# A change to a kernel

A Trainium2 kernel in Tile. Each change is traced through the code before it is run; then its result is given, and at the end why.

## The inputs

From the reference program:

~~~python
D_MODEL = 1024
BATCH = 1
SEQ = 512
DEPTH = 1
LRU_WIDTH = 1024
LRU_BLOCKS = 16
LRU_BLOCK_W = LRU_WIDTH // LRU_BLOCKS
CONV_WIDTH = 4
LRU_C = 8.0
HEAD_DIM = 64
N_Q_HEADS = 16
N_KV_HEADS = 4
Q_PER_KV = N_Q_HEADS // N_KV_HEADS
ATTN_WIDTH = N_Q_HEADS * HEAD_DIM
KV_WIDTH = N_KV_HEADS * HEAD_DIM
WINDOW = 128
BLOCK = 128
ROPE_THETA = 10000.0
D_FF = 2816
MACARON_SCALE = 0.5
NORM_EPS = 1e-6
MASK_VALUE = -1e30
IN_WIDTH = 2 * LRU_WIDTH + ATTN_WIDTH + 2 * KV_WIDTH + 2 * D_MODEL
IN_SPLITS = (
    LRU_WIDTH,
    2 * LRU_WIDTH,
    2 * LRU_WIDTH + ATTN_WIDTH,
    2 * LRU_WIDTH + ATTN_WIDTH + KV_WIDTH,
    2 * LRU_WIDTH + ATTN_WIDTH + 2 * KV_WIDTH,
    2 * LRU_WIDTH + ATTN_WIDTH + 2 * KV_WIDTH + D_MODEL,
)
kernel_name = "hybrid_rglru_swa_sink_macaron_block"
_drawn_inputs = setup_inputs
def setup_inputs(seed: int = 0) -> dict:
    key = jax.random.key(seed)
    ks = jax.random.split(key, 24)
    def nrm(k, shape, scale):
        return jax.random.normal(k, shape, jnp.float32) * scale
    def gain(k, shape):
        return 1.0 + 0.05 * jax.random.normal(k, shape, jnp.float32)
    u = jax.random.uniform(ks[13], (DEPTH, LRU_WIDTH), jnp.float32, minval=0.9, maxval=0.999)
    a0 = u ** (1.0 / LRU_C)
    lam = jnp.log(a0) - jnp.log1p(-a0)
    return {
        "x": nrm(ks[0], (BATCH, SEQ, D_MODEL), 1.0),
        "ffn1_pre_g": gain(ks[1], (DEPTH, D_MODEL)),
        "ffn1_w_gu": nrm(ks[2], (DEPTH, D_MODEL, 2 * D_FF), D_MODEL ** -0.5),
        "ffn1_w_down": nrm(ks[3], (DEPTH, D_FF, D_MODEL), D_FF ** -0.5),
        "ffn1_post_g": gain(ks[4], (DEPTH, D_MODEL)),
        "mix_pre_g": gain(ks[5], (DEPTH, D_MODEL)),
        "w_in": nrm(ks[6], (DEPTH, D_MODEL, IN_WIDTH), D_MODEL ** -0.5),
        "conv_w": nrm(ks[7], (DEPTH, CONV_WIDTH, LRU_WIDTH), CONV_WIDTH ** -0.5),
        "conv_b": nrm(ks[8], (DEPTH, LRU_WIDTH), 0.01),
        "lru_w_a": nrm(ks[9], (DEPTH, LRU_BLOCKS, LRU_BLOCK_W, LRU_BLOCK_W), LRU_BLOCK_W ** -0.5),
        "lru_b_a": nrm(ks[10], (DEPTH, LRU_WIDTH), 0.01),
        "lru_w_x": nrm(ks[11], (DEPTH, LRU_BLOCKS, LRU_BLOCK_W, LRU_BLOCK_W), LRU_BLOCK_W ** -0.5),
        "lru_b_x": nrm(ks[12], (DEPTH, LRU_WIDTH), 0.01),
        "lru_lambda": lam,
        "attn_sinks": nrm(ks[14], (DEPTH, N_Q_HEADS), 0.5),
        "w_proj_lru": nrm(ks[15], (DEPTH, LRU_WIDTH, D_MODEL), LRU_WIDTH ** -0.5),
        "w_proj_attn": nrm(ks[16], (DEPTH, ATTN_WIDTH, D_MODEL), ATTN_WIDTH ** -0.5),
        "w_out": nrm(ks[17], (DEPTH, D_MODEL, D_MODEL), D_MODEL ** -0.5),
        "mix_post_g": gain(ks[18], (DEPTH, D_MODEL)),
        "ffn2_pre_g": gain(ks[19], (DEPTH, D_MODEL)),
        "ffn2_w_gu": nrm(ks[20], (DEPTH, D_MODEL, 2 * D_FF), D_MODEL ** -0.5),
        "ffn2_w_down": nrm(ks[21], (DEPTH, D_FF, D_MODEL), D_FF ** -0.5),
        "ffn2_post_g": gain(ks[22], (DEPTH, D_MODEL)),
    }
def setup_inputs(seed=0):
    import zlib
    import numpy as np
    out = dict(_drawn_inputs(seed))
    spreads = {}
    factors = {'lru_b_a': 32.715, 'lru_b_x': 22.541, 'attn_sinks': 4.726, 'ffn2_post_g': 3.575}
    for name, (base, spread) in spreads.items():
        noise = np.random.default_rng([zlib.crc32(name.encode()), seed]).standard_normal(out[name].shape)
        drawn = base * np.exp(spread * noise) if base else spread * noise
        out[name] = __import__('jax').numpy.asarray(drawn.astype(out[name].dtype))
    for name, factor in factors.items():
        out[name] = (out[name] * factor).astype(out[name].dtype)
    return out
~~~

## The kernel

This version passes the check below.

~~~python
from contextlib import ExitStack
import concourse.bass as bass
import concourse.tile as tile
from concourse import mybir
from concourse.masks import make_identity
from concourse._compat import with_exitstack
F32 = mybir.dt.float32
F32R = mybir.dt.float32r
AF = mybir.ActivationFunctionType
ALU = mybir.AluOpType
AX = mybir.AxisListType
PSUM = bass.MemoryType.PSUM
DRAM = bass.MemoryType.DRAM
P = 128
Y0, Y1 = 2, 1
T = 512
NT = T // P
D = 1024
KD = D // P
FF = 2816
KF = FF // P
EPS = 1e-6
NH = 16
NKV = 4
HD = 64
SQRT_2_PI = 0.7978845608028654
GELU_C = 0.044715
@with_exitstack
def hybrid_block_kernel(ctx, tc, x, gains, gu1, dn1, w_x, w_gate, w_qkv, w_gl, w_ga, w_pl, w_pa,
                        w_o, gu2, dn2, vecs, bd, sinks, rope, mask, out):
    nc = tc.nc
    V, A, G, PE, SP = nc.vector, nc.scalar, nc.gpsimd, nc.tensor, nc.sync
    const = ctx.enter_context(tc.tile_pool(name="const", bufs=1))
    upool = ctx.enter_context(tc.tile_pool(name="upool", bufs=1))
    big = ctx.enter_context(tc.tile_pool(name="big", bufs=15))
    rawp = ctx.enter_context(tc.tile_pool(name="rawp", bufs=3))
    t4p = ctx.enter_context(tc.tile_pool(name="t4p", bufs=5))
    t2p = ctx.enter_context(tc.tile_pool(name="t2p", bufs=10))
    small = ctx.enter_context(tc.tile_pool(name="small", bufs=8))
    psum = ctx.enter_context(tc.tile_pool(name="psum", bufs=8, space=PSUM))
    dram = ctx.enter_context(tc.tile_pool(name="dram", bufs=1, space=DRAM))
    def bank(name):
        return psum.tile([P, 512], F32, name=name, tag="bank")
    def t4(name, dtype=F32):
        return t4p.tile([P, 1024], dtype, name=name, tag="t4")
    def t2(name, dtype=F32):
        return t2p.tile([P, 512], dtype, name=name, tag="t2")
    def b8(name, shape, dtype=F32):
        return big.tile(shape, dtype, name=name, tag="b8")
    def sm(name, n=1):
        return small.tile([P, n], F32, name=name, tag=f"sm{n}")
    worder = []
    for gu, dn in ((gu1, dn1), (gu2, dn2)):
        worder += [gu[j, i] for j in range(KF) for i in range(2)]
        worder += [dn[c] for c in range(KF)]
        if gu is gu1:
            worder += [w_x[c] for c in range(4)] + [w_qkv[0, i] for i in range(4)]
            worder += [w_x[c] for c in range(4, 8)] + [w_qkv[1, i] for i in range(4)]
            worder += [w_gate[c] for c in range(8)] + [w_qkv[2, i] for i in range(4)]
            worder += [w[c] for c in range(8) for w in (w_gl, w_pl)]
            worder += [w[c] for c in range(8) for w in (w_ga, w_pa)]
            worder += [w_o[c] for c in range(8)]
    AHEAD = 2
    RAHEAD = 3
    raws = []
    wready = []
    wdma = []
    wpos = [0]
    def wload(upto):
        while len(raws) < min(upto, len(worder)):
            n = len(raws)
            raw = rawp.tile([P, 1024], F32, name=f"wraw{n}", tag="wraw")
            wdma.append(SP.dma_start(raw, worder[n]))
            raws.append(raw)
    def wsplit(upto):
        while len(wready) < min(upto, len(worder)):
            n = len(wready)
            w = b8(f"w{n}", [P, 2, 1024], F32R)
            A.copy(w[:, 0, :], raws[n])
            V.tensor_tensor(out=w[:, 1, :], in0=raws[n], in1=w[:, 0, :].bitcast(F32), op=ALU.subtract)
            wready.append((w[:, 0, :], w[:, 1, :]))
            wload(n + 1 + RAHEAD)
    def wget():
        i = wpos[0]
        wpos[0] += 1
        wsplit(i + 1 + AHEAD)
        return wready[i]
    live = []
    def start(gen):
        n = next(gen, None)
        if n is not None:
            live.append([gen, n])
    def tick():
        for item in list(live):
            item[1] -= 1
            if item[1] <= 0:
                n = next(item[0], None)
                if n is None:
                    live.remove(item)
                else:
                    item[1] = n
    def mm3(o, ah, al, bh, bl, start, stop):
        PE.matmul(o, lhsT=ah, rhs=bh, start=start, stop=False)
        PE.matmul(o, lhsT=ah, rhs=bl, start=False, stop=False)
        PE.matmul(o, lhsT=al, rhs=bh, start=False, stop=stop)
    def gain_pair(i, n, name):
        t = b8(name, [P, 2, D])
        for j in range(n):
            (SP if name == "g_pre1" else A).dma_start(t[:, j, :], gains[i + j].partition_broadcast(P))
        return t[:, 0, :], t[:, 1, :]
    xv = x.rearrange("(t p) d -> t p d", p=P)
    ov = out.rearrange("(t p) d -> t p d", p=P)
    xin = []
    for t in range(NT):
        xt = b8(f"x_{t}", [P, 2, D])
        SP.dma_start(xt[:, 0, :], xv[t])
        xin.append(xt)
        if t == 0:
            g_pre = gain_pair(0, 1, "g_pre1")[0]
        if t >= 1:
            wload(t)
    ident = const.tile([P, P], F32, name="ident")
    make_identity(nc, ident)
    mhalf = const.tile([P, 1], F32, name="mhalf")
    G.memset(mhalf, -0.5)
    def rstd(ms, name):
        r = sm(name)
        G.tensor_tensor(out=r, in0=ms, in1=mhalf, op=ALU.pow)
        return r
    def new_u(name):
        uh = upool.tile([P, KD, T], F32R, name=f"{name}h", tag="uh")
        ul = upool.tile([P, KD, T], F32R, name=f"{name}l", tag="ul")
        return uh, ul
    def normalise(h, un, t, g, name):
        ms = sm(f"{name}ms{t}")
        A.activation(un, h, AF.Square, scale=1.0 / 32.0, accum_out=ms)
        me = sm(f"{name}me{t}")
        V.tensor_scalar_add(me, ms, EPS)
        r = rstd(me, f"{name}r{t}")
        V.scalar_tensor_tensor(out=un, in0=h, scalar=r, in1=g, op0=ALU.mult, op1=ALU.mult)
        return un
    def to_features(un, t, u, name):
        uh, ul = u
        for half in range(2):
            b = bank(f"{name}tp{t}{half}")
            for i in range(4):
                k = 4 * half + i
                PE.transpose(out=b[:, i * P:(i + 1) * P], in_=un[:, k * P:(k + 1) * P], identity=ident)
            bv = b.rearrange("p (k t) -> p k t", k=4)
            sl = (slice(None), slice(4 * half, 4 * half + 4), slice(t * P, (t + 1) * P))
            A.copy(uh[sl], bv)
            V.tensor_tensor(out=ul[sl], in0=bv, in1=uh[sl].bitcast(F32), op=ALU.subtract)
    def post_norm(banks, t, g, rh, scale, name, dst=None):
        ms2 = sm(f"{name}ps{t}", 2)
        res, h = rh[:, 0, :], rh[:, 1, :]
        for i in range(2):
            A.activation(h[:, i * 512:(i + 1) * 512], banks[i], AF.Square, scale=1.0 / 32.0,
                         accum_out=ms2[:, i:i + 1])
        me = sm(f"{name}pe{t}")
        V.tensor_scalar(out=me, in0=ms2[:, 0:1], scalar1=ms2[:, 1:2], scalar2=EPS, op0=ALU.add, op1=ALU.add)
        r = rstd(me, f"{name}pr{t}")
        for i in range(2):
            sl = slice(i * 512, (i + 1) * 512)
            V.scalar_tensor_tensor(out=h[:, sl], in0=banks[i], scalar=r, in1=g[:, sl], op0=ALU.mult, op1=ALU.mult)
            if dst is not None:
                V.scalar_tensor_tensor(out=h[:, sl], in0=h[:, sl], scalar=scale, in1=res[:, sl],
                                       op0=ALU.mult, op1=ALU.add)
                (SP if i == 0 else A).dma_start(dst[:, sl], h[:, sl])
        if dst is None:
            V.scalar_tensor_tensor(out=h, in0=h, scalar=scale, in1=res, op0=ALU.mult, op1=ALU.add)
        return h
    def feat_chunk(b, w, u, tok):
        wh, wl = w
        for k in range(KD):
            ks = slice(k * P, (k + 1) * P)
            mm3(b[:, tok], wh[:, ks], wl[:, ks], u[0][:, k, tok], u[1][:, k, tok], k == 0, k == KD - 1)
    ALL = slice(0, T)
    HALVES = (slice(0, T // 2), slice(T // 2, T))
    def first_four(u, name, done):
        first = []
        for i in range(4):
            first.append((wget(), bank(f"{name}{i}")))
        for tok in HALVES:
            for i, (w, b) in enumerate(first):
                feat_chunk(b, w, u, tok)
                tick()
                if tok is HALVES[1]:
                    done(i, b)
    def split_chunk(p, ph, pl, i):
        A.copy(ph[:, i, :], p[:, i, :])
        V.tensor_tensor(out=pl[:, i, :], in0=p[:, i, :], in1=ph[:, i, :].bitcast(F32), op=ALU.subtract)
    def gate_up(u, name):
        ps = []
        sp = []
        def split(c):
            if c % 4 == 0:
                sp.append((b8(f"{name}ph{c // 4}", [P, 4, T], F32R), b8(f"{name}pl{c // 4}", [P, 4, T], F32R)))
            split_chunk(ps[c // 4], *sp[-1], c % 4)
        def chunk(c):
            if c + 2 < KF and c >= 2:
                split(c + 2)
            return sp[c // 4]
        def tail(j, bg, bu):
            if j % 4 == 0:
                ps.append(b8(f"{name}p{j // 4}", [P, 4, T]))
            s = t2(f"{name}s{j}")
            A.activation(s, bg, AF.Tanh, scale=0.5)
            V.scalar_tensor_tensor(out=s, in0=s, scalar=1.0, in1=bg, op0=ALU.add, op1=ALU.mult)
            V.scalar_tensor_tensor(out=ps[-1][:, j % 4, :], in0=s, scalar=0.5, in1=bu, op0=ALU.mult, op1=ALU.mult)
        bs = []
        def done(i, b):
            bs.append(b)
            if i % 2 == 1:
                tail(i // 2, bs[i - 1], b)
        first_four(u, f"{name}f", done)
        for j in range(2, KF):
            bb = []
            for i in range(2):
                w = wget()
                b = bank(f"{name}g{j}{i}")
                feat_chunk(b, w, u, ALL)
                tick()
                bb.append(b)
            tail(j, *bb)
            if j >= KF - 4:
                split(j - KF + 4)
        return chunk
    def token_out(chunk, n, epilogue, name, TAIL=5):
        banks = {}
        def block(t, c, w, half):
            ph, pl = chunks[c]
            ts_ = slice(t * P, (t + 1) * P)
            if (t, half) not in banks:
                banks[t, half] = bank(f"{name}o{t}{half}")
            ns = slice(half * 512, (half + 1) * 512)
            mm3(banks[t, half], ph[:, c % 4, ts_], pl[:, c % 4, ts_], w[0][:, ns], w[1][:, ns], c == 0, c == n - 1)
        chunks = {}
        tail = []
        for c in range(n):
            w = wget()
            chunks[c] = chunk(c)
            if c < n - TAIL:
                for t in range(NT):
                    for half in range(2):
                        block(t, c, w, half)
                tick()
            else:
                tail.append((c, w))
        for t in range(NT):
            for half in range(2):
                for c, w in tail:
                    block(t, c, w, half)
            start(epilogue(t, (banks[t, 0], banks[t, 1])))
            tick()
    def boundary(src, dst, g_post, g_pre, u, scale, name):
        rhs = []
        def residual():
            t = len(rhs)
            if t < NT:
                rh = b8(f"{name}rh{t}", [P, 2, D])
                A.dma_start(rh[:, 0, :], src[t])
                rhs.append(rh)
        residual()
        residual()
        def epilogue(t, banks):
            residual()
            h = post_norm(banks, t, g_post, rhs[t], scale, f"{name}q", dst[t] if g_pre is None else None)
            if g_pre is None:
                return
            un = normalise(h, t4(f"{name}un{t}"), t, g_pre, f"{name}n")
            A.dma_start(dst[t], h)
            yield 3
            to_features(un, t, u, f"{name}n")
        return epilogue
    u1 = new_u("u1")
    def first_norm(t):
        un = normalise(xin[t][:, 0, :], xin[t][:, 1, :], t, g_pre, "n1")
        if t >= 2:
            yield t - 1
        to_features(un, t, u1, "n1")
    for t in range(NT):
        start(first_norm(t))
        if t < 2:
            wsplit(t + 1)
    chunk1 = gate_up(u1, "f1")
    g_post, g_pre = gain_pair(1, 2, "g_b1")
    u2 = new_u("u2")
    hs = [dram.tile([P, D], F32, name=f"h_spill{t}") for t in range(NT)]
    token_out(chunk1, KF, boundary(xv, hs, g_post, g_pre, u2, 0.5, "b1"), "f1")
    vec = const.tile([P, 8, KD], F32, name="vec")
    sink = const.tile([P, NH], F32, name="sink")
    cs = const.tile([P, 2, NT, HD // 2], F32, name="cs")
    msk = const.tile([P, 2 * P], F32, name="msk")
    with tc.issue_after(wdma[2 * KF].ins):
        SP.dma_start(vec, vecs)
        SP.dma_start(sink, sinks.partition_broadcast(P))
        SP.dma_start(cs, rope)
        SP.dma_start(msk, mask)
    hb = const.tile([P, 2, KD], F32, name="hb")
    V.tensor_scalar_mul(hb, vec[:, 5:7, :], 0.5)
    lam = vec[:, 7, :]
    sp = const.tile([P, KD], F32, name="sp")
    z = const.tile([P, KD], F32, name="z")
    q2 = const.tile([P, KD], F32, name="q2")
    A.activation(z, lam, AF.Abs)
    A.activation(z, z, AF.Exp, scale=-1.0)
    V.tensor_scalar_add(q2, z, 2.0)
    V.reciprocal(q2, q2)
    V.tensor_tensor(out=z, in0=z, in1=q2, op=ALU.mult)
    V.tensor_tensor(out=q2, in0=z, in1=z, op=ALU.mult)
    V.tensor_scalar_mul(sp, q2, 1.0 / 17.0)
    for d in range(15, 1, -2):
        V.scalar_tensor_tensor(out=sp, in0=sp, scalar=1.0 / d, in1=q2, op0=ALU.add, op1=ALU.mult)
    V.scalar_tensor_tensor(out=sp, in0=sp, scalar=1.0, in1=z, op0=ALU.add, op1=ALU.mult)
    V.tensor_scalar(out=z, in0=lam, scalar1=-1.0, scalar2=0.0, op0=ALU.mult, op1=ALU.max)
    V.scalar_tensor_tensor(out=sp, in0=sp, scalar=2.0, in1=z, op0=ALU.mult, op1=ALU.add)
    nsp = const.tile([P, KD], F32, name="nsp")
    V.tensor_scalar_mul(nsp, sp, -4.0)
    bdt = []
    for i in range(2):
        raw = t4(f"bdraw{i}")
        A.dma_start(raw, bd[i])
        t = b8(f"bd{i}", [P, 2, D], F32R)
        A.copy(t[:, 0, :], raw)
        V.tensor_tensor(out=t[:, 1, :], in0=raw, in1=t[:, 0, :].bitcast(F32), op=ALU.subtract)
        bdt.append(t)
    def lru_chunk(c, b, a4, m4, bx4, last):
        i = c % 4
        xc = t2(f"xc{c}")
        A.activation(xc, b, AF.Identity, scale=vec[:, 3, c:c + 1], bias=vec[:, 4, c:c + 1])
        for s in range(1, 4):
            V.scalar_tensor_tensor(out=xc[:, s:], in0=b[:, :T - s], scalar=vec[:, 3 - s, c:c + 1], in1=xc[:, s:],
                                   op0=ALU.mult, op1=ALU.add)
        xh, xl = t2(f"xch{c}", F32R), t2(f"xcl{c}", F32R)
        A.copy(xh, xc)
        V.tensor_tensor(out=xl, in0=xc, in1=xh.bitcast(F32), op=ALU.subtract)
        yield Y1 if c >= 4 else Y0
        cb = slice(c * P, (c + 1) * P)
        br, bi = bank(f"r{c}"), bank(f"i{c}")
        mm3(br, bdt[0][:, 0, cb], bdt[0][:, 1, cb], xh, xl, True, True)
        mm3(bi, bdt[1][:, 0, cb], bdt[1][:, 1, cb], xh, xl, True, True)
        tr = t2(f"tr{c}")
        A.activation(tr, br, AF.Tanh, scale=0.5, bias=hb[:, 0, c:c + 1])
        ti = bx4[:, i, :]
        A.activation(ti, bi, AF.Tanh, scale=0.5, bias=hb[:, 1, c:c + 1])
        V.scalar_tensor_tensor(out=ti, in0=ti, scalar=1.0, in1=xc, op0=ALU.add, op1=ALU.mult)
        A.activation(a4[:, i, :], tr, AF.Exp, scale=nsp[:, c:c + 1], bias=nsp[:, c:c + 1])
        A.activation(tr, tr, AF.Tanh, scale=nsp[:, c:c + 1], bias=nsp[:, c:c + 1])
        A.activation(m4[:, i, :], a4[:, i, :], AF.Square)
        V.scalar_tensor_tensor(out=m4[:, i, :], in0=m4[:, i, :], scalar=1.0, in1=tr, op0=ALU.add, op1=ALU.mult)
        if not last:
            return
        yield 1
        V.tensor_scalar_min(m4, m4, 0.0)
        A.activation(m4, m4, AF.Sqrt, scale=-0.25)
        for i in range(4):
            yield 1
            V.tensor_tensor(out=bx4[:, i, :], in0=bx4[:, i, :], in1=m4[:, i, :], op=ALU.mult)
            V.tensor_tensor_scan(out=m4[:, i, :], data0=a4[:, i, :], data1=bx4[:, i, :], initial=0.0,
                                 op0=ALU.mult, op1=ALU.add)
    hl = []
    def x_group(gi):
        a4, m4, bx4 = (b8(f"{n}{gi}", [P, 4, T]) for n in ("la", "lm", "lb"))
        hl.append(m4)
        cr = range(4 * gi, 4 * gi + 4)
        if gi == 0:
            first_four(u2, "x", lambda c, b: start(lru_chunk(c, b, a4, m4, bx4, c == cr[-1])))
        else:
            for c in cr:
                w = wget()
                b = bank(f"x{c}")
                feat_chunk(b, w, u2, ALL)
                tick()
                start(lru_chunk(c, b, a4, m4, bx4, c == cr[-1]))
    def qkv_group(gi, unit=lambda i: None):
        bs = [bank(f"qkv{gi}_{t}") for t in range(NT)]
        for kk in range(4):
            wh, wl = wget()
            for t in range(NT):
                for k2 in range(2):
                    k = 2 * kk + k2
                    ns = slice(k2 * 512, (k2 + 1) * 512)
                    ts_ = slice(t * P, (t + 1) * P)
                    mm3(bs[t], u2[0][:, k, ts_], u2[1][:, k, ts_], wh[:, ns], wl[:, ns], k == 0, k == KD - 1)
            tick()
            unit(kk)
        return bs
    def rotate(b, n, t, name):
        zv = b[:, :n * HD].rearrange("p (h e) -> p h e", e=HD // 2)
        sh = [P, 2 * n, HD // 2]
        za, zb = t2(f"{name}a"), t2(f"{name}b")
        av = za[:, :n * HD].rearrange("p (h e) -> p h e", e=HD // 2)
        bv = zb[:, :n * HD].rearrange("p (h e) -> p h e", e=HD // 2)
        V.tensor_tensor(out=av, in0=zv, in1=cs[:, 0, t:t + 1, :].broadcast_to(sh), op=ALU.mult)
        V.tensor_tensor(out=bv, in0=zv, in1=cs[:, 1, t:t + 1, :].broadcast_to(sh), op=ALU.mult)
        a5 = av.rearrange("p (h two) e -> p h two e", two=2)
        b5 = bv.rearrange("p (h two) e -> p h two e", two=2)
        G.tensor_tensor(out=a5[:, :, 0, :], in0=a5[:, :, 0, :], in1=b5[:, :, 1, :], op=ALU.subtract)
        G.tensor_tensor(out=a5[:, :, 1, :], in0=a5[:, :, 1, :], in1=b5[:, :, 0, :], op=ALU.add)
        return za[:, :n * HD].rearrange("p (h e) -> p h e", e=HD)
    def kv_tile(b, t, kp, vt):
        ko = rotate(b, NKV, t, f"ko{t}")
        ks = t4(f"ks{t}", F32R).rearrange("p (s g u e) -> p s g u e", s=2, g=NKV, u=2)
        kb = ko.rearrange("p g (u e) -> p g u e", u=1).broadcast_to([P, NKV, 2, HD])
        A.copy(ks[:, 0], kb)
        V.tensor_tensor(out=ks[:, 1], in0=kb, in1=ks[:, 0].bitcast(F32), op=ALU.subtract)
        vv = b[:, NKV * HD:].rearrange("p (g e) -> p g e", e=HD)
        A.copy(vt[:, t, :, 0, :], vv)
        V.tensor_tensor(out=vt[:, t, :, 1, :], in0=vv, in1=vt[:, t, :, 0, :].bitcast(F32), op=ALU.subtract)
        yield 1 + t
        for s in range(2):
            b = bank(f"kt{t}{s}")
            for g in range(NKV):
                PE.transpose(out=b[:, g * P:(g + 1) * P],
                             in_=ks[:, s, g].rearrange("p u e -> p (u e)").bitcast(F32), identity=ident)
            for i in range(2):
                bv = b[:, 2 * i * P:(2 * i + 2) * P].rearrange("p (g k) -> p g k", g=2)
                if s == 0:
                    A.copy(kp[i][:, s, t], bv)
                else:
                    V.tensor_copy(kp[i][:, s, t], bv)
    def q_tile(b, t, gi, qt):
        qo = rotate(b, 8, t, f"qo{gi}{t}")
        qs = t4(f"qs{gi}{t}", F32R).rearrange("p (h s e) -> p h s e", h=8, s=2)
        A.copy(qs[:, :, 0, :], qo)
        V.tensor_tensor(out=qs[:, :, 1, :], in0=qo, in1=qs[:, :, 0, :].bitcast(F32), op=ALU.subtract)
        yield 1 + t
        for half in range(2):
            b = bank(f"qtp{gi}{t}{half}")
            for i in range(4):
                PE.transpose(out=b[:, i * P:(i + 1) * P],
                             in_=qs[:, 4 * half + i].rearrange("p s e -> p (s e)").bitcast(F32), identity=ident)
            bv = b.rearrange("p (h k) -> p h k", h=4)
            dst = qt[t // 2][:, t % 2, 4 * half:4 * half + 4, :]
            if half == 0:
                A.copy(dst, bv)
            else:
                V.tensor_copy(dst, bv)
    def attend(g, n, qt, kp, vt, y):
        nm = f"at{g}{n}"
        nk = 1 if n == 0 else 2
        W = nk * P
        tiles = slice(n - nk + 1, n + 1)
        s = t4(f"{nm}s")[:, :4 * W].rearrange("p (h w) -> p h w", h=4)
        mk = msk[:, 2 * P - W:].rearrange("p (o w) -> p o w", o=1).broadcast_to([P, 2, W])
        for half in range(2):
            b = bank(f"{nm}b{half}")
            for i in range(2):
                q = qt[n // 2][:, n % 2, (g % 2) * 4 + 2 * half + i, :]
                o = b[:, i * W:(i + 1) * W].rearrange("p (a k) -> p a k", a=nk)
                for sgn in range(2):
                    PE.matmul(o, lhsT=q, rhs=kp[g // 2][:, sgn, tiles, g % 2, :], start=sgn == 0, stop=sgn == 1)
            V.scalar_tensor_tensor(out=s[:, 2 * half:2 * half + 2, :],
                                   in0=b[:, :2 * W].rearrange("p (h w) -> p h w", h=2), scalar=HD ** -0.5, in1=mk,
                                   op0=ALU.mult, op1=ALU.add)
        sk = sink[:, 4 * g:4 * g + 4]
        mx = sm(f"{nm}m", 4)
        V.reduce_max(mx, s, axis=AX.X)
        V.tensor_tensor(out=mx, in0=mx, in1=sk, op=ALU.max)
        es = sm(f"{nm}e", 4)
        V.tensor_tensor(out=es, in0=sk, in1=mx, op=ALU.subtract)
        V.tensor_scalar_mul(mx, mx, -1.0)
        ss = sm(f"{nm}ss", 4)
        for j in range(4):
            A.activation(s[:, j, :], s[:, j, :], AF.Exp, bias=mx[:, j:j + 1], accum_out=ss[:, j:j + 1])
        A.activation(es, es, AF.Exp)
        V.tensor_tensor(out=ss, in0=ss, in1=es, op=ALU.add)
        V.reciprocal(ss, ss)
        G.tensor_tensor(out=s, in0=s, in1=ss.rearrange("p (h o) -> p h o", o=1).broadcast_to([P, 4, W]), op=ALU.mult)
        yield 2
        pt = []
        for kb in range(nk):
            b = bank(f"{nm}t{kb}")
            for j in range(4):
                PE.transpose(out=b[:, j * P:(j + 1) * P], in_=s[:, j, kb * P:(kb + 1) * P], identity=ident)
            ph, pl = t2(f"{nm}ph{kb}", F32R), t2(f"{nm}pl{kb}", F32R)
            A.copy(ph, b)
            V.tensor_tensor(out=pl, in0=b, in1=ph.bitcast(F32), op=ALU.subtract)
            pt.append((ph, pl))
        yield 1
        o = bank(f"{nm}o")
        for kb in range(nk):
            v = vt[:, n - nk + 1 + kb, g].rearrange("p s e -> p (s e)")
            for i in range(2):
                PE.matmul(o, lhsT=v, rhs=pt[kb][i], start=kb + i == 0, stop=kb + i == nk)
        r = g % 2
        own, oth = slice(HD * r, HD * r + HD), slice(HD * (1 - r), HD * (1 - r) + HD)
        tmp = t2(f"{nm}c")
        A.copy(tmp[own, :], o[oth, :])
        V.tensor_tensor(out=y[own, :, n * P:(n + 1) * P], in0=o[own, :].rearrange("p (h q) -> p h q", h=4),
                        in1=tmp[own, :].rearrange("p (h q) -> p h q", h=4), op=ALU.add)
    yl = []
    def gate_chunk(c):
        w = wget()
        b = bank(f"gt{c}")
        feat_chunk(b, w, u2, ALL)
        if c % 4 == 0:
            yl.append((b8(f"ylh{c}", [P, 4, T], F32R), b8(f"yll{c}", [P, 4, T], F32R)))
        p = t2(f"gp{c}")
        A.activation(p, b, AF.Square)
        V.scalar_tensor_tensor(out=p, in0=p, scalar=1.0 / GELU_C, in1=b, op0=ALU.add, op1=ALU.mult)
        A.activation(p, p, AF.Tanh, scale=SQRT_2_PI * GELU_C)
        V.scalar_tensor_tensor(out=p, in0=p, scalar=1.0, in1=b, op0=ALU.add, op1=ALU.mult)
        V.scalar_tensor_tensor(out=p, in0=p, scalar=0.5, in1=hl[c // 4][:, c % 4, :], op0=ALU.mult, op1=ALU.mult)
        yh, yo = yl[-1]
        A.copy(yh[:, c % 4, :], p)
        V.tensor_tensor(out=yo[:, c % 4, :], in0=p, in1=yh[:, c % 4, :].bitcast(F32), op=ALU.subtract)
        tick()
    def sig_gate(c, src, name):
        w = wget()
        b = bank(f"{name}g{c}")
        feat_chunk(b, w, u2, ALL)
        s = t2(f"{name}s{c}")
        A.activation(s, b, AF.Tanh, scale=0.5)
        tick()
        wh, wl = wget()
        b = bank(f"{name}p{c}")
        for k in range(KD):
            ks = slice(k * P, (k + 1) * P)
            sh, sl = src[k // 4]
            mm3(b, wh[:, ks], wl[:, ks], sh[:, k % 4, :], sl[:, k % 4, :], k == 0, k == KD - 1)
        tick()
        return s, b
    x_group(0)
    bs = qkv_group(0)
    kp = [b8(f"kp{i}", [P, 2, NT, 2, P], F32R) for i in range(2)]
    vt = b8("vt", [P, NT, NKV, 2, HD], F32R)
    for t in range(NT):
        start(kv_tile(bs[t], t, kp, vt))
    x_group(1)
    def q_group(gi, unit=lambda i: None):
        bs = qkv_group(1 + gi, unit)
        qt = [b8(f"qt{gi}{i}", [P, 2, 8, P], F32R) for i in range(2)]
        for t in range(NT):
            start(q_tile(bs[t], t, gi, qt))
        return qt
    q0 = q_group(0)
    y0 = b8("ya0", [P, 4, T])
    todo = [(g, n) for n in range(NT) for g in range(2)]
    def next_attend(*a):
        if todo:
            g, n = todo.pop(0)
            start(attend(g, n, q0 if g < 2 else q1, kp, vt, y0 if g < 2 else y1))
    for c in range(KD):
        gate_chunk(c)
        if c >= 1:
            next_attend()
    q1 = q_group(1, next_attend)
    y1 = b8("ya1", [P, 4, T])
    ya = []
    def split_y(src, name):
        d = b8(f"{name}h", [P, 4, T], F32R), b8(f"{name}l", [P, 4, T], F32R)
        ya.append(d)
        for i in range(4):
            split_chunk(src, *d, i)
            yield 1
    m1 = []
    todo += [(g, n) for n in range(NT) for g in range(2, 4)]
    for c in range(KD):
        s, b = sig_gate(c, yl, "gl")
        if c % 4 == 0:
            m1.append(b8(f"m1{c}", [P, 4, T]))
        V.scalar_tensor_tensor(out=m1[-1][:, c % 4, :], in0=s, scalar=1.0, in1=b, op0=ALU.add, op1=ALU.mult)
        if c == 0:
            start(split_y(y0, "ya0"))
        next_attend()
        if c % 2 == 1:
            next_attend()
    while live:
        tick()
    start(split_y(y1, "ya1"))
    while live:
        tick()
    mg = []
    for c in range(KD):
        s, b = sig_gate(c, ya, "ga")
        if c % 4 == 0:
            mg.append((b8(f"mgh{c}", [P, 4, T], F32R), b8(f"mgl{c}", [P, 4, T], F32R)))
        V.scalar_tensor_tensor(out=s, in0=s, scalar=1.0, in1=b, op0=ALU.add, op1=ALU.mult)
        V.tensor_tensor(out=s, in0=s, in1=m1[c // 4][:, c % 4, :], op=ALU.add)
        mh, ml = mg[-1]
        A.mul(mh[:, c % 4, :], s, 0.5)
        V.scalar_tensor_tensor(out=ml[:, c % 4, :], in0=s, scalar=0.5, in1=mh[:, c % 4, :].bitcast(F32),
                               op0=ALU.mult, op1=ALU.subtract)
    g_post, g_pre = gain_pair(3, 2, "g_b2")
    u3 = new_u("u3")
    hs2 = [dram.tile([P, D], F32, name=f"h2_spill{t}") for t in range(NT)]
    token_out(lambda c: mg[c // 4], KD, boundary(hs, hs2, g_post, g_pre, u3, 1.0, "b2"), "wo")
    chunk2 = gate_up(u3, "f2")
    g_post, _ = gain_pair(5, 1, "g_b3")
    token_out(chunk2, KF, boundary(hs2, ov, g_post, None, None, 0.5, "b3"), "f2")
_VECS = ["conv_b", "lru_b_a", "lru_b_x", "lru_lambda"]
def _layout(inputs):
    import numpy as np
    c = np.ascontiguousarray
    f = {k: np.asarray(v)[0] for k, v in inputs.items()}
    a = {}
    a["x"] = c(f["x"])
    a["gains"] = np.stack([f[n] for n in ("ffn1_pre_g", "ffn1_post_g", "mix_pre_g", "mix_post_g",
                                          "ffn2_pre_g", "ffn2_post_g")])
    def gu(w):
        return c(w.reshape(KD, P, 2, KF, P).transpose(3, 2, 1, 0, 4).reshape(KF, 2, P, D))
    def chunks(w):
        return c(w.reshape(KD, P, KD, P).transpose(2, 1, 0, 3).reshape(KD, P, D))
    a["gu1"], a["dn1"] = gu(f["ffn1_w_gu"]), c(f["ffn1_w_down"].reshape(KF, P, D))
    w = f["w_in"]
    a["w_x"], a["w_gate"] = chunks(w[:, D:2 * D]), chunks(w[:, :D])
    qkv = np.stack([w[:, 3072:3584], w[:, 2048:2560], w[:, 2560:3072]])
    a["w_qkv"] = c(qkv.reshape(3, 4, 2, P, 512).transpose(0, 1, 3, 2, 4).reshape(3, 4, P, 1024))
    a["w_gl"], a["w_ga"] = chunks(w[:, 3584:4608]), chunks(w[:, 4608:])
    a["w_pl"] = chunks(f["w_proj_lru"])
    wa = f["w_proj_attn"].reshape(2, 2, 4, HD, D).transpose(0, 2, 1, 3, 4).reshape(D, D)
    a["w_pa"] = chunks(wa)
    a["w_o"] = c(f["w_out"].reshape(KD, P, D))
    a["gu2"], a["dn2"] = gu(f["ffn2_w_gu"]), c(f["ffn2_w_down"].reshape(KF, P, D))
    vec = [f["conv_w"][i] for i in range(4)] + [f[n] for n in _VECS]
    a["vecs"] = c(np.stack(vec).reshape(8, KD, P).transpose(2, 0, 1))
    bd = np.zeros((2, 2, HD, KD, 2, HD), np.float32)
    wb = np.stack([f["lru_w_a"], f["lru_w_x"]]).reshape(2, KD, 2, HD, HD)
    for r in range(2):
        bd[:, r, :, :, r, :] = wb[:, :, r].transpose(0, 2, 1, 3)
    a["bd"] = bd.reshape(2, P, D)
    a["sinks"] = f["attn_sinks"]
    half = HD // 2
    inv = (10000.0 ** (-np.arange(half) / half)).astype(np.float32)
    ang = np.arange(T, dtype=np.float32)[:, None] * inv[None, :]
    a["rope"] = c(np.stack([np.cos(ang), np.sin(ang)]).astype(np.float32).reshape(2, NT, P, half).transpose(2, 0, 1, 3))
    qi, si = np.arange(P)[:, None], np.arange(2 * P)[None, :]
    a["mask"] = np.where((si > qi) & (si <= qi + P), 0.0, -1e30).astype(np.float32)
    return a
_OUTS = [((1, 512, 1024), "float32")]
def kernel(**inputs):
    import numpy as _np
    import concourse.bacc as _bacc
    import concourse.tile as _tile
    from concourse import mybir as _mybir
    from concourse.bass_utils import run_bass_kernel_spmd as _run
    nc = _bacc.Bacc("TRN2", target_bir_lowering=False, num_devices=1)
    arrays, args = {}, []
    for name, a in _layout(inputs).items():
        arrays[f"in_{name}_dram"] = a
        args.append(nc.dram_tensor(f"in_{name}_dram", a.shape, _mybir.dt.from_np(a.dtype), kind="ExternalInput").ap())
    shape, dtype = _OUTS[0]
    o = nc.dram_tensor("out_0_dram", shape, _mybir.dt.from_np(_np.dtype(dtype)), kind="ExternalOutput").ap()
    args.append(o[0])
    with _tile.TileContext(nc) as tc:
        hybrid_block_kernel(tc, *args)
    r = _run(nc, [arrays], core_ids=[0])
    return r.results[0]["out_0_dram"]
~~~

## The check

Each version is built for the chip and then run in the instruction-level simulator with its race detector on. The run must end, and the outputs must be finite and agree with the reference within bounds. A version can fail by a data race, a semaphore race, a deadlock, NaN or inf, wrong values, a read of memory that it has not written, or a refusal by the build. The simulator fills memory that was never written with NaN and refuses most reads of bytes that still belong to an earlier tile. Tile gives a tile its slot at its first write; tiles of one tag take their slots in the order in which the code first writes them, while other ready work may be reordered; a deadlock over slots is found when the kernel is built. The race detector takes semaphore waits and drains, with what follows from them, as order. Queue order serves between TensorE's matmuls and transposes, except in the row-tile case below; on another engine it does not order a compute instruction's write after an earlier compute instruction's read, whatever the distance. It also counts as data races, when nothing orders them, two engines on one PSUM bank and 32-partition quadrant, reads included; two matmuls from different row tiles of one tiling mode into one bank and quadrant; and two Pool instructions in which different Q7 cores both read or both write the same 16 partitions, the cores being counted from each operand's start partition. A wait on an engine's compute instruction covers its earlier compute instructions. Most reads of SBUF or PSUM bytes last written under another tensor's name are refused, padding included.

## Change 1, to the kernel above

~~~diff
--- before.py
+++ after.py
@@ -13,6 +13,10 @@
 DRAM = bass.MemoryType.DRAM
 P = 128
 Y0, Y1 = 2, 1
+W0, W1 = 3, 2
+TA = (5, 5, 5)
+TF = 4
+AT0, AT1 = (2, 3, 4, 5, 6, 7), (0, 1)
 T = 512
 NT = T // P
 D = 1024
@@ -225,7 +229,7 @@
             if j >= KF - 4:
                 split(j - KF + 4)
         return chunk
-    def token_out(chunk, n, epilogue, name, TAIL=5):
+    def token_out(chunk, n, epilogue, name, TAIL):
         banks = {}
         def block(t, c, w, half):
             ph, pl = chunks[c]
@@ -269,7 +273,7 @@
                 return
             un = normalise(h, t4(f"{name}un{t}"), t, g_pre, f"{name}n")
             A.dma_start(dst[t], h)
-            yield 3
+            yield TF
             to_features(un, t, u, f"{name}n")
         return epilogue
     u1 = new_u("u1")
@@ -286,7 +290,7 @@
     g_post, g_pre = gain_pair(1, 2, "g_b1")
     u2 = new_u("u2")
     hs = [dram.tile([P, D], F32, name=f"h_spill{t}") for t in range(NT)]
-    token_out(chunk1, KF, boundary(xv, hs, g_post, g_pre, u2, 0.5, "b1"), "f1")
+    token_out(chunk1, KF, boundary(xv, hs, g_post, g_pre, u2, 0.5, "b1"), "f1", TA[0])
     vec = const.tile([P, 8, KD], F32, name="vec")
     sink = const.tile([P, NH], F32, name="sink")
     cs = const.tile([P, 2, NT, HD // 2], F32, name="cs")
@@ -467,7 +471,7 @@
         V.tensor_tensor(out=ss, in0=ss, in1=es, op=ALU.add)
         V.reciprocal(ss, ss)
         G.tensor_tensor(out=s, in0=s, in1=ss.rearrange("p (h o) -> p h o", o=1).broadcast_to([P, 4, W]), op=ALU.mult)
-        yield 2
+        yield W0
         pt = []
         for kb in range(nk):
             b = bank(f"{nm}t{kb}")
@@ -477,7 +481,7 @@
             A.copy(ph, b)
             V.tensor_tensor(out=pl, in0=b, in1=ph.bitcast(F32), op=ALU.subtract)
             pt.append((ph, pl))
-        yield 1
+        yield W1
         o = bank(f"{nm}o")
         for kb in range(nk):
             v = vt[:, n - nk + 1 + kb, g].rearrange("p s e -> p (s e)")
@@ -543,9 +547,9 @@
             start(attend(g, n, q0 if g < 2 else q1, kp, vt, y0 if g < 2 else y1))
     for c in range(KD):
         gate_chunk(c)
-        if c >= 1:
+        if c in AT0:
             next_attend()
-    q1 = q_group(1, next_attend)
+    q1 = q_group(1, lambda i: next_attend() if i in AT1 else None)
     y1 = b8("ya1", [P, 4, T])
     ya = []
     def split_y(src, name):
@@ -561,7 +565,7 @@
         if c % 4 == 0:
             m1.append(b8(f"m1{c}", [P, 4, T]))
         V.scalar_tensor_tensor(out=m1[-1][:, c % 4, :], in0=s, scalar=1.0, in1=b, op0=ALU.add, op1=ALU.mult)
-        if c == 0:
+        if c == 2:
             start(split_y(y0, "ya0"))
         next_attend()
         if c % 2 == 1:
@@ -585,10 +589,10 @@
     g_post, g_pre = gain_pair(3, 2, "g_b2")
     u3 = new_u("u3")
     hs2 = [dram.tile([P, D], F32, name=f"h2_spill{t}") for t in range(NT)]
-    token_out(lambda c: mg[c // 4], KD, boundary(hs, hs2, g_post, g_pre, u3, 1.0, "b2"), "wo")
+    token_out(lambda c: mg[c // 4], KD, boundary(hs, hs2, g_post, g_pre, u3, 1.0, "b2"), "wo", TA[1])
     chunk2 = gate_up(u3, "f2")
     g_post, _ = gain_pair(5, 1, "g_b3")
-    token_out(chunk2, KF, boundary(hs2, ov, g_post, None, None, 0.5, "b3"), "f2")
+    token_out(chunk2, KF, boundary(hs2, ov, g_post, None, None, 0.5, "b3"), "f2", TA[2])
 _VECS = ["conv_b", "lru_b_a", "lru_b_x", "lru_lambda"]
 def _layout(inputs):
     import numpy as np
~~~

### Trace

1. Hunks in order.
 - New constants: `W0, W1 = 3, 2`, `TA = (5, 5, 5)`, `TF = 4`, `AT0`, `AT1`.
 - `token_out` loses the default of `TAIL`; its three calls now pass `TA[0]`, `TA[1]`, `TA[2]`.
 - `yield 3` in `boundary` becomes `yield TF`. This touches the `t4` slots of `un`, two PSUM banks per `to_features`, and tiles `u2` and `u3` (tags `uh`, `ul`, one slot each).
 - `attend`: `yield 2` becomes `yield W0` (life of `s`, tag `t4`); `yield 1` becomes `yield W1` (life of `ph`, `pl`, tag `t2`).
 - Attends start at gate chunks 2 to 7 and at units 0 and 1 of the second q group.
 - `split_y(y0, ...)` starts at `c == 2` instead of `c == 0` (tag `b8`, 15 slots).

2. `TAIL`. All three values are 5, the former default, and every call supplies one. Nothing moves. Closed.

3. Which attends run? `todo` holds 8 pairs. `AT0` pops six: (0,0), (1,0), (0,1), (1,1), (0,2), (1,2). Units 0 and 1 pop (0,3) and (1,3). The list is then empty, so no `g >= 2` pair reaches `q1` or `y1` before they are bound. The `q0` tiles are filled after 1 to 4 gate ticks: (0,0) starts after three ticks, and n = 2 first starts after the tick of c = 6. Closed.

4. Is `y0` complete before `split_y` reads it? An attend now needs 3 + 2 = 5 ticks. The last one, (1,3), starts after the tick of kk = 1. Its ticks are kk = 2, kk = 3, two in `sig_gate(0)`, and the first in `sig_gate(1)`, which makes five. `split_y` starts at the end of c = 2, later in the code. `y1` is drained by `while live: tick()`. Closed.

5. `t4`, 5 slots, around the second q group. (0,3) starts at kk = 0 and reaches its transposes at kk = 3, so its `s` is done. (1,3) has had two ticks and still holds `s`. The four `q_tile` starts each hold a `qs`. 1 + 4 = 5, exactly full. The first tick of `sig_gate(0)` runs the second phase of (1,3) and finishes `q_tile` 0. In the m1 loop at most three `s` tiles are open together, plus any `qs` not yet finished: at c = 0, two `qs` and one `s`. Closed.

6. `t2`, 10 slots. When the q tiles start, (1,2) and (0,3) each hold four tiles of `ph`, `pl`; `rotate` adds `za` and `zb`, giving 10. At c = 6 of the m1 loop, (2,2) and (3,2) hold 8, with `s` and `tmp` giving 10. In the gate loop the peak is 4 + 4 + `tmp` = 9. Closed, with nothing spare.

7. `b8`, 15 slots, with the split moved to c = 2. At that point: `kp` 1, `vt` 1, `q1` at most 2, `yl` 4, `y0` 1, `m1` 1, prefetched weights 2, which is 12; the two `ya0` tiles make 14. The next weight waits at most for the matmuls of an already loaded weight, which need no later `b8` tile. `y1` is first written at the first tick of c = 3, when the weight after that can be consumed, and `qt1[0]` is already free after (3,1). `y0` ends at the first tick of c = 4. No cycle appears.

8. `TF = 4`: does `to_features` still precede its consumers in the code? The tail of `token_out` runs, for each t, `start(epilogue(t, ...))` followed by `tick()`. `start` stores the yielded 4 and each tick subtracts one.
 - t = 0: ticks after t = 0, 1, 2, 3 give 3, 2, 1, 0. `to_features(0)` runs at the last tail tick.
 - t = 1: ticks after t = 1, 2, 3 give 3, 2, 1. It has not run when `token_out` returns.
 - t = 2 is left at 2, t = 3 at 3.

 With the former 3, tile t = 1 reached 0 at the tick after t = 3, so tokens 0 to 255 were ready on return.

9. Is there a tick between that return and the first use of `u2`? The constants, the softplus chain and the `bdt` splits call no `tick`. `x_group(0)` calls `first_four(u2, "x", ...)`, which first does four `wget()` calls; `wget` goes to `wsplit` and `wload`, neither of which ticks. Next comes:
 `for tok in HALVES:` / `feat_chunk(b, w, u, tok)` / `tick()`.
 The first `tok` is `slice(0, 256)`. `feat_chunk` reads `u[0][:, k, tok]` and `u[1][:, k, tok]` for k = 0 to 7, hence tokens 128 to 255 of both tiles. Only the tick after this first chunk brings t = 1 to 0 and emits `A.copy(uh[sl], bv)` for tokens 128 to 255. The read stands before its writer in the code.

10. Can dependency tracking rescue this? Tile takes dependencies from accesses already traced. At the first `feat_chunk` the only write to `u2` is `to_features(0)`, columns 0 to 127 of each k. The later write becomes a write after the read and is held behind it, so the scheduler is not free to put it first.

11. What lies in those bytes? `new_u` uses tags `uh` and `ul` in `upool` with `bufs=1`, so `u2` occupies the slot of `u1`. `to_features(0)` of `u2` gives it the slot and covers only tokens 0 to 127. Tokens 128 to 255 were last written under the name of `u1`. The simulator refuses most reads of bytes last written under another tensor's name, so the outcome is likely a refused read rather than finite wrong numbers.

12. Second half: does it matter? The second half-pass starts after four ticks, by which time t = 2 (two more ticks) and t = 3 (three more) have run. Only chunk i = 0 of the first half is at fault. The same happens in `gate_up(u3, "f2")`, since the "wo" call has the same tail and `u3` reuses the slot again. `first_norm` for `u1` has its own yields and is untouched; the last boundary returns before any yield.

13. Could a slot deadlock be met at the build first, because of `TF`? `un` tiles: at t = 3 four are open, five slots exist. Afterwards un1 to un3 plus a `bdraw` make at most five. PSUM: the eight output banks are all consumed by `post_norm` calls, later ones included, none of which needs a `to_features` bank; after that, x0's bank and the two of `to_features` fit. Deadlock is not indicated.

14. Weighing. The certain fault on every schedule is the first `feat_chunk` of `x_group(0)` reading tokens 128 to 255 of `u2`, because `yield TF` with 4 leaves tile 1 one tick short. The exactly full `t2`, `t4` and `b8` pools are only possible build trouble, and their counts closed. The forecast is a refused read of another tile's bytes.

Verdict before the run: it reads memory that it has not written, or goes out of bounds (chance of passing: 3 in 100).

### Result

The version read memory that it had not written, or went out of bounds.

~~~text
RuntimeError: Attempt to read data for sbuf tensor u2h_1723 (id: 153) accessed memory that's potentially conflicting with
  - u1h_104 (line 135, id: 16)
~~~

## Trying a fix

Steps 8, 9 and 11 of the trace found this fault. The refused read is of `u2h_1723`, over bytes still owned by `u1h_104`: tokens 128 to 255, read before `to_features` for t = 1. `TF = 4` is the fault, and 3 cures both boundaries that use it.

~~~diff
--- before.py
+++ after.py
@@ -16,5 +16,5 @@
 W0, W1 = 3, 2
 TA = (5, 5, 5)
-TF = 4
+TF = 3
 AT0, AT1 = (2, 3, 4, 5, 6, 7), (0, 1)
 T = 512
~~~

With 3, t = 0 and t = 1 reach zero inside the tail of `token_out`; t = 2 and t = 3 follow after the first two chunks of the first half, before the second half reads them. The boundary order is again the passing kernel's. The attend and `split_y` moves stay; the failing version got through the build with them. A later fault in that part, hidden so far by the early stop, is the remaining risk, and it is small. Chance of passing: 94 in 100.

The patched version passed the check.

The run confirms that the patched version passes; it was not run on a chip. `TF = 3` cures the fault: tile 1 is written before the first chunk in both boundaries, through the one constant. It gives up the longer delay before `to_features`. The attend delays, `AT0`, `AT1` and the later `split_y` remain, passed together and not tested alone. The code shows no other place to mend.

## Why change 1 failed

The deciding rule is the check's own: most reads of bytes last written under another tensor's name are refused, the matmul reads here among them. The first kernel's `yield 3` kept the first `feat_chunk` within it: the count for tile 1, 3, 2, 1, 0, runs its `to_features` at the last tail tick.

A chip would be harmed (not run): the program itself multiplies features of `u1` for those tokens.

The trace in hindsight. Steps 8 and 9 decided it; recounted, both hold.

Step 6 is false in a side count: "In the gate loop the peak is 4 + 4 + `tmp` = 9". Attends start at c = 2 and transpose three ticks later, so by c = 7 only (0,0), (1,0) and (0,1) have transposed, and the first two hold 2 tiles each. Attends hold at most 2 + 4 = 6 `ph`/`pl` tiles there. The 4 + 4 + `tmp` case first comes in the second q group.

The first result settles that the build met no slot deadlock, which steps 5, 6, 7 and 13 weighed. The `u3` fault of step 12 was not reached in that run; the patched version lacks it.

To carry over. When a generator's tick delay is changed, count the ticks left at the return of the starting loop and check that every tile is written, in code order, before the first chunk that reads it, above all where a one-slot tag still holds the previous tensor.
